# A change to a kernel

A Trainium2 kernel in Tile. Each change is traced through the code before it is run; then its result is given, and at the end why.

## The inputs

From the reference program:

~~~python
D_MODEL = 1024
BATCH = 1
SEQ = 512
DEPTH = 2
HEAD_DIM = 64
PLE_DIM = 256
GRID_W = 64
ROPE_THETA = 10000.0
RMS_EPS = 1e-6
D_FF = 2816
A_HEADS = 12
A_KV_HEADS = 4
A_GROUP = A_HEADS // A_KV_HEADS
A_RADIUS = 128
B_PAIRS = ((128, 1), (512, 4), (2048, 16))
B_SLOTS = 4
B_HEADS = B_SLOTS * len(B_PAIRS)
C_HEADS = D_MODEL // HEAD_DIM
NA_KH = 8
NA_KW = 16
A_Q = A_HEADS * HEAD_DIM
A_KV = A_KV_HEADS * HEAD_DIM
B_W = B_HEADS * HEAD_DIM
AB_IN = A_Q + 2 * A_KV + 3 * B_W
AB_OUT = A_Q + B_SLOTS * HEAD_DIM
C_IN = 3 * C_HEADS * HEAD_DIM
C_OUT = C_HEADS * HEAD_DIM
N_EVEN = (DEPTH + 1) // 2
N_ODD = DEPTH // 2
NEG_INF = -1e30
kernel_name = 'hybrid_banded_dilated_neighbourhood_encoder'
_drawn_inputs = setup_inputs
def setup_inputs(seed: int = 0) -> dict:
    key = jax.random.key(seed)
    ks = jax.random.split(key, 21)
    d = D_MODEL
    def nrm(k, shape, scale):
        return scale * jax.random.normal(k, shape, jnp.float32)
    def gain(k, shape):
        return 1.0 + 0.05 * jax.random.normal(k, shape, jnp.float32)
    return {
        'x': nrm(ks[0], (BATCH, SEQ, d), 1.0),
        'p': nrm(ks[1], (DEPTH, BATCH, SEQ, PLE_DIM), 1.0),
        'norm_ffn1': gain(ks[2], (DEPTH, d)),
        'ffn1_w_gate': nrm(ks[3], (DEPTH, d, D_FF), d ** -0.5),
        'ffn1_w_up': nrm(ks[4], (DEPTH, d, D_FF), d ** -0.5),
        'ffn1_w_down': nrm(ks[5], (DEPTH, D_FF, d), D_FF ** -0.5),
        'norm_mix': gain(ks[6], (DEPTH, d)),
        'w_in_ab': nrm(ks[7], (N_EVEN, d, AB_IN), d ** -0.5),
        'sink_a': nrm(ks[8], (N_EVEN, A_HEADS), 0.5),
        'w_out_ab': nrm(ks[9], (N_EVEN, AB_OUT, d), AB_OUT ** -0.5),
        'w_in_c': nrm(ks[10], (N_ODD, d, C_IN), d ** -0.5),
        'rpb_c': nrm(ks[11], (N_ODD, C_HEADS, 2 * NA_KH - 1, 2 * NA_KW - 1), 0.5),
        'w_out_c': nrm(ks[12], (N_ODD, C_OUT, d), C_OUT ** -0.5),
        'norm_ffn2': gain(ks[13], (DEPTH, d)),
        'ffn2_w_gate': nrm(ks[14], (DEPTH, d, D_FF), d ** -0.5),
        'ffn2_w_up': nrm(ks[15], (DEPTH, d, D_FF), d ** -0.5),
        'ffn2_w_down': nrm(ks[16], (DEPTH, D_FF, d), D_FF ** -0.5),
        'norm_ple': gain(ks[17], (DEPTH, d)),
        'w_ple_gate': nrm(ks[18], (DEPTH, d, d), d ** -0.5),
        'w_ple_proj': nrm(ks[19], (DEPTH, PLE_DIM, d), PLE_DIM ** -0.5),
        'norm_final': gain(ks[20], (d,)),
    }
def setup_inputs(seed=0):
    import zlib
    import numpy as np
    out = dict(_drawn_inputs(seed))
    spreads = {}
    factors = {'norm_mix': 4.055, 'sink_a': 8.0, 'norm_ple': 4.932}
    for name, (base, spread) in spreads.items():
        noise = np.random.default_rng([zlib.crc32(name.encode()), seed]).standard_normal(out[name].shape)
        drawn = base * np.exp(spread * noise) if base else spread * noise
        out[name] = __import__('jax').numpy.asarray(drawn.astype(out[name].dtype))
    for name, factor in factors.items():
        out[name] = (out[name] * factor).astype(out[name].dtype)
    return out
~~~

## The kernel

This version passes the check below. Parts that the changes do not touch are left out, as marked.

~~~python
from contextlib import ExitStack
import numpy as np
import concourse.bass as bass
import concourse.tile as tile
from concourse import mybir
from concourse._compat import with_exitstack
F32 = mybir.dt.float32
F32R = mybir.dt.float32r
BF16 = mybir.dt.bfloat16
AF = mybir.ActivationFunctionType
ALU = mybir.AluOpType
P = 128
T = 512
D = 1024
KC = D // P
DFF = 2816
NF = DFF // P
DEPTH = 2
HD = 64
GRID_W = 64
NA_KH, NA_KW = 8, 16
EPS = 1e-6
NEG = -1e30
NB = T // P
UNIT = 8 * P
N_NORM = 4 * DEPTH + 1
OPEN = 2
PART = .8
WARM = 12
FRONT = 4
FAST = range(5, NF)
SUMS = 0, 1, 2, 3
UP_AT = 3
LEAD = 6
ACTS = 62
TMPS = 8
WR = 5
RPB_W = 48
class Trunk:
    def __init__(self, ctx, tc, io):
        self.tc, self.nc, self.io = tc, tc.nc, io
        pool = lambda name, bufs, **kw: ctx.enter_context(tc.tile_pool(name=name, bufs=bufs, **kw))
        psum = bass.MemoryType.PSUM
        self.cp = pool("const", 1)
        self.sp = pool("small", 2)
        self.ap_ = pool("act", ACTS)
        self.tp = pool("tmp", TMPS)
        self.wr = pool("wraw", WR)
        self.wh = pool("whi", 4)
        self.wl = pool("wlo", 4)
        self.ps = pool("psmm", 3, space=psum)
        self.px = pool("pss", 2, space=psum)
        self.pt = pool("pst", 2, space=psum)
        self.po = pool("pso", 1, space=psum)
        self.dp = pool("dram", 1, space=bass.MemoryType.DRAM)
        self.n = 0
        self.ahead = []
        self.pinned = False
        self.open = {}
    def nm(self, s):
        self.n += 1
        return f"{s}_{self.n}"
    def tmp(self, dt=F32, shape=(P, T)):
        return self.tp.tile(list(shape), dt, tag="tmp", name=self.nm("tmp"))
    def act(self, dt=F32, shape=(P, T)):
        return self.ap_.tile(list(shape), dt, tag="act", name=self.nm("act"))
    def small(self, tag, shape, dt=F32, bufs=2):
        return self.sp.tile(list(shape), dt, tag=tag, name=self.nm(tag), bufs=bufs)
    def bank(self, pool=None, tag="mm"):
        pool = pool or self.ps
        return pool.tile([P, T], F32, tag=tag, name=self.nm(tag))
    def sbank(self):
        return self.bank(self.px, "sc")
    def tbank(self):
        return self.bank(self.pt, "tr")
    def obank(self):
        return self.bank(self.po, "ob")
    def setup(self):
        nc, io = self.nc, self.io
        self.gain = self.cp.tile([P, N_NORM, KC], F32, name="gain")
        nc.scalar.dma_start(self.gain, io["gain"])
        self.ident = self.cp.tile([P, P], F32, name="ident")
        self.ones = self.cp.tile([P, P], F32, name="ones")
        nc.vector.memset(self.ones, 1.0)
        self.mhalf = self.cp.tile([P, 8], F32, name="mhalf")
# ... lines 86 to 91 left out
        for _ in range(WARM):
            nc.tensor.matmul(bank, idle[:, 0:P], idle, start=True, stop=True)
        self.h, units = [], []
        w = io["gu1"][0, 0]
        q = UNIT // 4
        pieces = {0: ((0, 0, q), (0, q, 2 * q)), 1: ((0, 2 * q, UNIT),), UP_AT: ((1, 2 * q, UNIT), (1, 0, 2 * q))}
        self.begin_norm(0)
        self.pinned = True
        for n in range(KC + LEAD):
            if n < KC:
                self.h.append(self.act())
                nc.sync.dma_start(self.h[n], io["xT"][:, n, :])
            if n in (0, UP_AT):
                units.append(self.unit_tiles())
                nc.sync.dma_start(units[-1][0], w[:, :UNIT] if n else w[:, UNIT:])
            c = n - LEAD
            if c >= 0:
                last = self.norm_split(c)
                for j, a, b in pieces.get(c, ()):
                    self.split(*(y[:, a:b] for y in units[j]))
        self.pinned = False
        self.last = last
        self.ahead = [u[1:] for u in units]
        nc.sync.dma_start(self.ident, io["ident"])
    def put(self, ins):
        return self.tc.keep_in_program_order(ins) if self.pinned else ins
    def split(self, src, hi, lo, lo_eng=None):
        self.put(self.nc.scalar.activation(hi, src, AF.Copy))
        self.put((lo_eng or self.nc.vector).tensor_tensor(lo, src, hi.bitcast(F32), op=ALU.subtract))
    def lo_eng(self):
        self.turn = (self.turn + 1) % 3
        return self.nc.vector if self.turn else self.nc.gpsimd
    def unit_tiles(self):
        return (self.wr.tile([P, UNIT], F32, tag="wr", name=self.nm("wr")),
                self.wh.tile([P, UNIT], F32R, tag="wh", name=self.nm("wh")),
                self.wl.tile([P, UNIT], F32R, tag="wl", name=self.nm("wl")))
    def unit(self, src, cols=UNIT, lo_eng=None):
        nc = self.nc
        raw, hi, lo = self.unit_tiles()
        nc.sync.dma_start(raw[:, :cols], src)
        self.split(raw[:, :cols], hi[:, :cols], lo[:, :cols], lo_eng)
        return hi, lo
    def mm3(self, out, stat, mov, start, stop):
        mm = self.nc.tensor.matmul
        mm(out, stat[0], mov[0], start=start, stop=False)
        mm(out, stat[0], mov[1], start=False, stop=False)
        mm(out, stat[1], mov[0], start=False, stop=stop)
    def mm_unit(self, out, u, xs, start, stop):
        for i, x in enumerate(xs):
            w = (u[0][:, i * P:(i + 1) * P], u[1][:, i * P:(i + 1) * P])
            self.mm3(out, w, x, start and i == 0, stop and i == len(xs) - 1)
    def begin_norm(self, k):
        self.k = k
        self.xg = [None] * KC
        self.acc = self.rt = self.rc = None
    def norm_chunk(self, c):
        self.norm_split(c)
        self.norm_square(c)
    def norm_split(self, c):
        nc = self.nc
        h, g = self.h[c], self.gain[:, self.k, c:c + 1]
        if self.k < N_NORM - 1:
            hi, lo = self.act(F32R), self.act(F32R)
            ins = (self.put(nc.scalar.activation(hi, h, AF.Copy, scale=g)),
                   self.put(nc.vector.scalar_tensor_tensor(lo, h, g, hi.bitcast(F32), op0=ALU.mult, op1=ALU.subtract)))
            self.xg[c] = (hi, lo)
            return ins
    def norm_square(self, c):
        nc = self.nc
        sq = self.tmp() if c else self.small("ssq", [P, T], bufs=1)
        ins = nc.scalar.activation(sq, self.h[c], AF.Square)
        if self.k == 0:
            self.tc.keep_in_program_order(ins)
        if c == 0:
            self.acc = sq
        else:
            eng = nc.vector if c == KC - 1 or self.k == 0 else nc.gpsimd
            eng.tensor_tensor(self.acc, self.acc, sq, op=ALU.add)
    def stat(self, tag, cols):
        nc, n = self.nc, len(cols)
        ps = self.tbank()
        for i, x in enumerate(cols):
            nc.tensor.matmul(ps[:, i:i + 1], self.acc[:, x], self.ones[:, 0:1], start=True, stop=True)
        ms, r = self.small("ms", [P, NB]), self.small(tag, [P, NB])
        nc.vector.tensor_scalar(ms[:, :n], ps[:, :n], 1.0 / D, EPS, op0=ALU.mult, op1=ALU.add)
        nc.gpsimd.tensor_tensor(r[:, :n], ms[:, :n], self.mhalf[:, :n], op=ALU.pow)
        return r
    @property
    def rcol(self):
        if self.rc is None:
            self.rc = self.stat("rcol", [slice(i * P, (i + 1) * P) for i in range(NB)])
        return self.rc
    def spread(self, rcol):
        n = rcol.shape[-1]
        rp = self.tbank()[:, :n * P]
        for b in range(n):
            self.nc.tensor.transpose(rp[:, b * P:(b + 1) * P], rcol[:, b:b + 1].broadcast_to([P, P]), self.ident)
        return rp
    @property
    def R(self):
        if self.rt is None:
            self.rt = self.small("R", [P, T], bufs=1)
            self.nc.scalar.activation(self.rt, self.spread(self.rcol), AF.Copy)
        return self.rt
    def pair_front(self, w, m, first, ahead):
        nc = self.nc
        pgu = [self.bank(), self.sbank()]
        for j in range(2):
            u = self.ahead.pop(0) if self.ahead else self.unit(w[:, (1 - j) * UNIT:(2 - j) * UNIT])
            if not (first and m == 0):
                self.mm_pair(pgu[j], u, self.xg, j)
            elif j == 0:
                gate = u
            else:
                for k in range(KC):
                    self.mm_pair(pgu[0], gate, self.xg, 0, (k,))
                    if k >= UP_AT:
                        self.mm_pair(pgu[1], u, self.xg, 1, (k - UP_AT,))
                self.mm_pair(pgu[1], u, self.xg, 1, range(KC - UP_AT, KC))
            if j == 0 and m == 0 and not first:
                self.rcol
        if m == 0 and first:
            with ExitStack() as s:
                for ins in self.last:
                    s.enter_context(self.tc.issue_after(ins.ins))
                self.ahead = [self.unit(ahead[:, (1 - j) * UNIT:(2 - j) * UNIT]) for j in range(2)]
            for c in range(KC):
                self.norm_square(c)
        R = self.R
        t1, t2 = self.tmp(), self.tmp()
        nc.vector.tensor_tensor(t1, pgu[0], R, op=ALU.mult)
        nc.scalar.activation(t1, t1, AF.Silu)
        nc.vector.tensor_tensor(t2, pgu[1], R, op=ALU.mult)
        nc.vector.tensor_tensor(t2, t1, t2, op=ALU.mult)
        return t2
    def mm_pair(self, p, u, xs, j, ks=range(KC)):
        for k in ks:
            c = (k + KC // 2 * j) % KC * P
            self.mm3(p, (u[0][:, c:c + P], u[1][:, c:c + P]), xs[k], k == 0, k == KC - 1)
    def pair(self, w, y):
        nc = self.nc
        pgu = []
        for j in range(2):
            u = self.unit(w[:, (1 - j) * UNIT:(2 - j) * UNIT])
            p = self.sbank() if j else self.bank()
            self.mm_pair(p, u, y, j)
            pgu.append(p)
        t = self.tmp()
        nc.scalar.activation(t, pgu[0], AF.Silu)
        nc.vector.tensor_tensor(t, pgu[1], t, op=ALU.mult)
        return t
    def halves(self, c):
        nc, H = self.nc, T // 2
        v, out = [], []
        for k in (c, c + KC // 2):
            x = self.tmp()
            nc.vector.scalar_tensor_tensor(x, self.h[k], self.gain[:, self.k, k:k + 1], self.R, op0=ALU.mult, op1=ALU.mult)
            out.append(self.split_chunk(x, nc.vector))
            v += [x[:, :H], x[:, H:]]
        b11, b12, b21, b22 = v
        s, r = self.tmp(), self.tmp()
        t1, t2, t3, t4 = s[:, :H], s[:, H:], r[:, :H], r[:, H:]
        tt = nc.vector.tensor_tensor
        stt = nc.vector.scalar_tensor_tensor
        tt(t1, b11, b12, op=ALU.subtract)
        stt(t2, t1, -1.0, b22, op0=ALU.mult, op1=ALU.subtract)
        tt(t3, b22, b12, op=ALU.subtract)
        stt(t4, t2, -1.0, b21, op0=ALU.mult, op1=ALU.subtract)
        return (*out, [self.split_chunk(x, nc.vector) for x in (s, r)])
    def pair_fast(self, w, y, t):
        nc, H = self.nc, T // 2
        half, M = KC // 2, UNIT // 2
        ra, rs = [self.wr.tile([P, UNIT], F32, tag="wr", name=self.nm("wr")) for _ in range(2)]
        rb = self.tp.tile([P, T], F32, tag="rb", name=self.nm("rb"), bufs=2)
        dma = nc.sync.dma_start
        dma(rb, w[:, :M])
        dma(rs, w[:, M:M + UNIT])
        nc.gpsimd.dma_start(rs, w[:, :UNIT], accum_op=ALU.add)
        dma(ra, w[:, UNIT:])
        def parts(raw, n=UNIT):
            hi = self.wh.tile([P, UNIT], F32R, tag="wh", name=self.nm("wh"))
            lo = self.wl.tile([P, UNIT], F32R, tag="wl", name=self.nm("wl"))
            self.split(raw, hi[:, :n], lo[:, :n])
            return hi, lo
        tt = nc.vector.tensor_tensor
# ... lines 277 to 279 left out
        wr = parts(ra)
        l, r = slice(0, H), slice(H, T)
        ab, ed, cb = self.bank(), self.sbank(), self.obank()
        pa, pb, pc, pe, pd = ab[:, l], ab[:, r], cb[:, l], ed[:, l], ed[:, r]
        def product(out, w, off, xs, x, start, stop):
            for k in range(half):
                c = slice(off + k * P, off + (k + 1) * P)
                mm = nc.tensor.matmul
                mm(out, w[0][:, c], xs[k][0][:, x], start=start and k == 0, stop=False, skip_group_check=True)
                mm(out, w[0][:, c], xs[k][1][:, x], start=False, stop=False, skip_group_check=True)
                mm(out, w[1][:, c], xs[k][0][:, x], start=False, stop=stop and k == half - 1, skip_group_check=True)
        t12, t34 = [[t[k][j] for k in range(half)] for j in range(2)]
        gt, up, xy = self.tmp(), self.tmp(), self.tmp()
        product(pa, wa, 0, y[:half], l, True, False)
        product(pb, wa, M, y[half:], l, False, False)
        with self.tc.high_priority():
            copy = nc.scalar.activation(gt[:, l], pb, AF.Copy)
            tt(gt[:, l], pa, gt[:, l], op=ALU.add)
        with self.tc.issue_after(copy.ins):
            wb = parts(rb, M)
        product(pc, ws, M, t34, l, True, True)
        product(pd, ws, 0, t12, l, True, False)
        product(pa, wr, 0, t12, r, False, False)
        with self.tc.high_priority():
            nc.scalar.activation(xy[:, l], pa, AF.Copy)
        product(pe, wb, 0, t34, r, False, True)
        product(pa, wr, M, y[half:], r, False, True)
        tt(xy[:, r], pc, xy[:, l], op=ALU.add)
        two = lambda x: x.rearrange("p (a x) -> p a x", a=2)
        tt(two(up), two(ed), xy[:, r].unsqueeze(1).broadcast_to([P, 2, H]), op=ALU.add)
        nc.scalar.activation(gt[:, r], pa, AF.Copy)
        tt(gt[:, r], pd, gt[:, r], op=ALU.add)
        nc.scalar.activation(gt, gt, AF.Silu)
        nc.vector.scalar_tensor_tensor(gt, up, -1.0, gt, op0=ALU.mult, op1=ALU.mult)
        return gt
    def ffn(self, i, which, k_next):
        nc, io = self.nc, self.io
        gu, dn = io[f"gu{which}"], io[f"dn{which}"]
        first = i == 0 and which == 1
        a, y, t = [], [None] * KC, [None] * (KC // 2)
        if first:
            kept = io["xT"].rearrange("p c t -> c p t")
        else:
            kept = self.dp.tile([KC, P, T], F32, name=f"kept_{i}_{which}")
            for c in range(KC):
                nc.sync.dma_start(kept[c], self.h[c])
        for m in range(NF):
            if m < FRONT:
                r = self.pair_front(gu[i, m], m, first, gu[i, m + 1])
            elif m in FAST:
                r = self.pair_fast(gu[i, m], y, t)
            else:
                r = self.pair(gu[i, m], y)
            ah, al = self.act(F32R), self.act(F32R)
            self.split(r, ah, al)
            a.append((ah, al))
            for c, after in enumerate(SUMS):
                if m == after:
                    y[c], y[c + KC // 2], t[c] = self.halves(c)
        self.begin_norm(k_next)
        for m in range(KC):
            for c in range(m + 1 if m else 0, min(m + 2, KC)):
                self.h[c] = self.act()
                nc.sync.dma_start(self.h[c], kept[c])
            p = self.sbank() if m % 2 else self.bank()
            for s in range(0, NF, 8):
                e = min(NF, s + 8)
                u = self.unit(dn[i, m, :, s * P:e * P], (e - s) * P)
                self.mm_unit(p, u, a[s:e], s == 0, e == NF)
            h = self.h[m]
            nc.vector.scalar_tensor_tensor(h, p, 0.5, h, op0=ALU.mult, op1=ALU.add)
            self.norm_chunk(m)
    def project(self, src):
        u = self.unit(src, lo_eng=self.lo_eng())
        p = self.bank()
        self.mm_unit(p, u, self.xg, True, True)
        return p
    def stack_q(self, q):
        nc = self.nc
        out = []
        for hf in range(2):
            own, oth = slice(hf * HD, (hf + 1) * HD), slice((1 - hf) * HD, (2 - hf) * HD)
            t = self.act(F32R)
            nc.scalar.activation(t[own, :], q[own, :], AF.Copy)
            nc.vector.tensor_tensor(t[oth, :], q[own, :], t[own, :].bitcast(F32), op=ALU.subtract)
            out.append(t)
        return out
    def stack_k(self, k, low):
        nc = self.nc
        out = []
        for hf in range(2):
            own, oth = slice(hf * HD, (hf + 1) * HD), slice((1 - hf) * HD, (2 - hf) * HD)
            t = self.act(F32R)
            nc.scalar.activation(t[own, :], k[own, :], AF.Copy)
            nc.sync.dma_start(t[oth, :].bitcast(F32), t[own, :].bitcast(F32))
            nc.gpsimd.tensor_tensor(low[hf][own, :], k[own, :], t[own, :].bitcast(F32), op=ALU.subtract)
            out.append(t)
        return out
    def lows(self):
        out = []
        for hf in range(2):
            t = self.act(F32R)
            self.nc.gpsimd.memset(t[(1 - hf) * HD:(2 - hf) * HD, :].bitcast(F32), 0.0)
            out.append(t)
        return out
    def residues(self, v):
        out = []
        for r in range(4):
            if r % 2 == 0:
                two = self.act()
            t = two[:, r % 2 * 256:(r % 2 + 1) * 256]
            for b in range(NB):
                self.nc.sync.dma_start(t[b * 32:(b + 1) * 32, :], v[b][r::4, :])
            out.append(t)
        return out
    def project_v(self, src, view, rcol, parts=True):
        nc = self.nc
        banks = [self.bank(), self.bank()]
        ps = [banks[b // 2][:, b % 2 * 256:(b % 2 + 1) * 256] for b in range(NB)]
        for q in range(2):
            u = self.unit(src[:, q * UNIT:(q + 1) * UNIT], lo_eng=self.lo_eng())
            for kk in range(4):
                k = 4 * q + kk
                h, l = (x[:, kk * 256:(kk + 1) * 256] for x in u)
                for b in range(NB):
                    xh, xl = (view(x, b) for x in self.xg[k])
                    first, last = k == 0 and b % 2 == 0, k == KC - 1 and b % 2 == 1
                    nc.tensor.matmul(ps[b], xh, h, start=first, stop=False, skip_group_check=True)
                    nc.tensor.matmul(ps[b], xh, l, start=False, stop=False, skip_group_check=True)
                    nc.tensor.matmul(ps[b], xl, h, start=False, stop=last, skip_group_check=True)
        out = []
        for b in range(NB):
            r = rcol[:, b:b + 1]
            with self.tc.high_priority():
                if not parts:
                    v = self.act()[:, :256]
                    nc.scalar.activation(v, ps[b], AF.Copy, scale=r)
                else:
                    t = self.act(F32R)
                    v = t.rearrange("p (h x) -> p h x", h=4)
                    p = ps[b].rearrange("p (h x) -> p h x", h=4)
                    nc.scalar.activation(v[:, :, 0:HD], p, AF.Copy, scale=r)
                    nc.vector.scalar_tensor_tensor(v[:, :, HD:], p, r, v[:, :, 0:HD].bitcast(F32),
                                                   op0=ALU.mult, op1=ALU.subtract)
                    v = t
            out.append(v)
        return out
    def transposed(self, blocks):
        nc = self.nc
        n = len(blocks) * P
        t = self.tbank()
        for i, b in enumerate(blocks):
            nc.tensor.transpose(t[:, i * P:(i + 1) * P], b, self.ident)
        hi, lo = self.tmp(F32R), self.tmp(F32R)
        with self.tc.high_priority():
            self.split(t[:, :n], hi[:, :n], lo[:, :n])
        return hi[:, :n], lo[:, :n]
    def pv(self, out, v, p, start, stop):
        mm = self.nc.tensor.matmul
        mm(out, v, p[0], start=start, stop=False, skip_group_check=True)
        mm(out, v, p[1], start=False, stop=stop, skip_group_check=True)
    def windows_pv(self, o, es, vcol):
        for x in range(NB):
            qb = range(*self.window(x))
            blocks = []
            for b in qb:
                off = (x - self.window(b)[0]) * P
                blocks.append(es[b][:, off:off + P])
            hi, lo = self.transposed(blocks)
            self.pv(o[:, qb[0] * P:(qb[-1] + 1) * P], vcol(x), (hi, lo), x == 0, x == NB - 1)
    def out_part(self, w, m, mix, cs):
        if m not in self.open:
            self.open[m] = self.unit(w[m]), self.bank() if m < OPEN or m % 2 else self.sbank()
        u, p = self.open[m]
        for c in cs:
            ww = (u[0][:, c * P:(c + 1) * P], u[1][:, c * P:(c + 1) * P])
            self.mm3(p, ww, mix[c], c == 0, c == KC - 1)
        return p
    def out_proj(self, w, mix, done, k_next):
        nc = self.nc
        self.begin_norm(k_next)
        for m in range(KC):
            p = self.out_part(w, m, mix, range(done if m < OPEN else 0, KC))
            del self.open[m]
            nc.vector.tensor_tensor(self.h[m], p, self.h[m], op=ALU.add)
            self.norm_chunk(m)
    def rope(self, p, kind):
        nc = self.nc
        if self.cosr is None:
            self.cosr, self.sinr = self.act(), self.act()
            nc.vector.tensor_tensor(self.cosr, self.rot[0], self.R, op=ALU.mult)
            nc.vector.tensor_tensor(self.sinr, self.rot[1], self.R, op=ALU.mult)
        o, u = self.act(), self.tmp()
        if kind == "n":
            v = w = lambda x: x
        elif kind == "r":
            v, w = (lambda x: x.rearrange("p (r a) -> p a r", r=4)), (lambda x: x.rearrange("p (a r) -> p a r", r=4))
        else:
            v, w = (lambda x: x.rearrange("p (b r a) -> p b a r", b=NB, r=4)), (lambda x: x.rearrange("p (b a r) -> p b a r", b=NB, r=4))
        with self.tc.high_priority():
            nc.vector.tensor_tensor(v(u), w(p), w(self.sinr), op=ALU.mult)
            nc.vector.tensor_tensor(v(o), w(p), w(self.cosr), op=ALU.mult)
        for i in range(4):
            j = i ^ 1
            nc.gpsimd.dma_start(o[i * 32:(i + 1) * 32, :], u[j * 32:(j + 1) * 32, :], accum_op=ALU.add)
        return o
    def scores(self, q, k, hf, b, m):
        nc = self.nc
        lo, hi = self.window(b)
        n, off = (hi - lo) * P, (lo - b + 1) * P
        mask, st = m
        s = self.sbank()
        e = self.act()[:, :n]
        qq, kk = slice(b * P, (b + 1) * P), slice(lo * P, hi * P)
        for i in range(2):
            nc.tensor.matmul(s[:, :n], q[hf][:, qq], k[i][hf][:, kk], start=i == 0, stop=i == 1)
        nc.vector.tensor_tensor_reduce(e, s[:, :n], mask[:, off:off + n], op0=ALU.add, op1=ALU.max, scale=0.125,
                                       scalar=-3e38, accum_out=st)
        return e
    @staticmethod
    def window(b):
        return max(b - 1, 0), min(b + 2, NB)
    def ab(self, k_next):
        nc, io = self.nc, self.io
        cos, sin = self.act(), self.act()
        nc.sync.dma_start(cos, io["cos"])
        nc.sync.dma_start(sin, io["sin"])
        self.rot, self.cosr = (cos, sin), None
        m_a, m_b0, m_br = self.act(), self.act(), self.act()
        nc.sync.dma_start(m_a[:, :384], io["mask_a"])
        nc.sync.dma_start(m_b0[:, :384], io["mask_b0"])
        nc.sync.dma_start(m_br[:, :256], io["mask_br"])
        sink = self.small("sink", [P, 12])
        nc.sync.dma_start(sink, io["sink"].partition_broadcast(P))
        self.turn = 1
        mix = [None] * KC
        w = io["qk_ab"]
        nat = lambda x, b: x[:, b * P:(b + 1) * P]
        v = {}
        t = {}
        def proj(key, i, kind):
            return key, 1, lambda: t.__setitem__(key, self.rope(self.project(w[i]), kind))
        def proj_a(gp):
            def k_step():
                k, low = self.rope(self.project(w[12 + 4 * gp]), "n"), self.lows()
                t["ak", gp] = (self.stack_k(k, low), low)
            def q_step(j):
                t["aq", gp, j] = self.stack_q(self.rope(self.project(w[13 + 4 * gp + j]), "n"))
            return [(("ak", gp), 1, k_step)] + [(("aq", gp, j), 1, lambda j=j: q_step(j)) for j in range(3)]
        def proj_b(sp):
            def q_step():
                t["bq", sp, 0] = self.stack_q(self.rope(self.project(w[6 * sp]), "b"))
            def k_step():
                k, low = self.rope(self.project(w[6 * sp + 1]), "n"), self.lows()
                t["bk", sp, 0] = (self.stack_k(k, low), low)
            steps = [(("bk", sp, 0), 1, k_step), (("bq", sp, 0), 1, q_step)]
            for g in (1, 2):
                steps.append(proj(("bq", sp, g), 6 * sp + 2 * g, "r"))
                steps.append(proj(("bk", sp, g), 6 * sp + 2 * g + 1, "r"))
            return steps
        def proj_v(key, i):
            if i < 2:
                f = lambda: v.__setitem__(key, self.project_v(io["v_ab"][i], nat, self.rcol))
            else:
                f = lambda: v.__setitem__(key, self.residues(
                    self.project_v(io["v_ab"][i], nat, self.rcol, parts=False)))
            return [(key, 2.4, f)]
        a0, a1 = proj_a(0), proj_a(1)
        fill = (a0[:2] + proj_v("va", 0) + a0[2:] + a1 + proj_b(0) + proj_v("vb", 1) + proj_v(("vr", 0), 2)
                + proj_b(1) + proj_v(("vr", 1), 3))
        steps = (self.a_steps(0, t, v, m_a, sink, mix) + self.a_steps(1, t, v, m_a, sink, mix)
                 + self.b_steps(0, t, v, m_b0, m_br, mix) + self.b_steps(1, t, v, m_b0, m_br, mix))
        fill += [(("o", m), PART, lambda m=m: self.out_part(io["o_ab"], m, mix, range(6))) for m in range(OPEN)]
        self.weave(steps, fill, after={("o", 0): 26})
        self.out_proj(io["o_ab"], mix, 6, k_next)
    @staticmethod
    def weave(steps, fill, lead=1, after=()):
        by, after = {}, dict(after)
        for i, (needs, _, _) in enumerate(steps):
            for k in needs:
                by.setdefault(k, i)
        end = len(steps) + lead
        for i in range(len(fill) - 1, 0, -1):
            name, prev = fill[i][0], fill[i - 1][0]
            by[prev] = min(by.get(prev, end), by.get(name, end))
        total, work = sum(f[1] for f in fill), sum(s[1] for s in steps)
        n, done, past = 0, 0, 0
        for i, (_, weight, f) in enumerate(steps):
            while n < len(fill) and after.get(fill[n][0], 0) <= i and (
                    by.get(fill[n][0], end) <= i + lead or (done + fill[n][1]) * work <= past * total):
                done += fill[n][1]
                fill[n][2]()
                n += 1
            f()
            past += weight
        for _, _, f in fill[n:]:
            f()
    def split_chunk(self, raw, lo_eng=None):
        hi, lo = self.act(F32R), self.act(F32R)
        self.split(raw, hi, lo, lo_eng or self.nc.gpsimd)
        return hi, lo
    def a_steps(self, gp, t, v, m_a, sink, mix):
        heads = [(hf, j) for j in range(3) for hf in range(2)]
        es, raw = {}, {}
        def soft(hf, j):
            h = 6 * gp + 3 * hf + j
            es[hf, j] = self.a_soft(t["aq", gp, j], t["ak", gp], hf, sink[:, h:h + 1], m_a)
        def pv(hf, j):
            if hf == 0:
                raw[j] = self.act()
            g = 2 * gp + hf
            o = self.obank()
            self.windows_pv(o, es[hf, j], lambda x: v["va"][x][:, g * P:(g + 1) * P])
            self.half_sum(o, slice(hf * HD, (hf + 1) * HD), raw[j])
            if hf:
                mix[3 * gp + j] = self.split_chunk(raw[j])
        steps = []
        for i in range(len(heads) + 1):
            if i < len(heads):
                steps.append(([("ak", gp), ("aq", gp, heads[i][1])], 1, lambda h=heads[i]: soft(*h)))
            if i:
                steps.append((["va"], 1, lambda h=heads[i - 1]: pv(*h)))
        return steps
    def a_soft(self, q, k, hf, s, m_a):
        nc = self.nc
        st = self.small("st_a", [P, 5, NB])
        mx, neg, den, snk, rd = (st[:, i, :] for i in range(5))
        es = [self.scores(q, k, hf, b, (m_a, mx[:, b:b + 1])) for b in range(NB)]
        nc.vector.tensor_scalar(neg, mx, s, -1.0, op0=ALU.max, op1=ALU.mult)
        nc.vector.tensor_scalar(snk, neg, s, None, op0=ALU.add)
        nc.scalar.activation(snk, snk, AF.Exp)
        for b in range(NB):
# ... lines 612 to 616 left out
        return es
    def b_steps(self, sp, t, v, m_b0, m_br, mix):
        nc = self.nc
        c = {}
        def soft(hf):
# ... lines 622 to 628 left out
            for r in range(0, 4, 2):
                s = self.sbank()
                e = self.act()
                for i in range(2):
                    rr = slice((r + i) * P, (r + i + 1) * P)
                    for g in (1, 2):
                        nc.tensor.matmul(s[:, (2 * i + g - 1) * P:(2 * i + g) * P], t["bq", sp, g][rows, rr],
                                         t["bk", sp, g][rows, rr], start=True, stop=True)
                for i in range(2):
                    x = slice(2 * i * P, 2 * (i + 1) * P)
# ... lines 639 to 646 left out
        def merge():
# ... lines 648 to 655 left out
            nc.vector.tensor_tensor(zs, s0[:, :, 0], st[:, :, 0, 1], op=ALU.max)
            nc.vector.tensor_tensor(w[:, :, 0], s0[:, :, 0], zs, op=ALU.subtract)
            nc.vector.tensor_tensor(w[:, :, 1], st[:, :, 0, 1], zs, op=ALU.subtract)
            nc.scalar.activation(w, w, AF.Exp)
            nc.vector.tensor_tensor(z[:, :, 0], w[:, :, 0], s0[:, :, 1], op=ALU.mult)
# ... lines 661 to 673 left out
        def pv_r():
            o = self.obank()
            for r in range(4):
# ... lines 677 to 683 left out
                for hf in range(2):
                    for g in range(2):
                        i = h = 2 * hf + g
                        nc.tensor.matmul(o[hf * HD:(hf + 1) * HD, r * P:(r + 1) * P],
                                         v["vr", sp][r][:, h * HD:(h + 1) * HD], pt[:, i * P:(i + 1) * P],
                                         start=g == 0, stop=g == 1)
            c["x"] = self.tmp()
            nc.scalar.activation(c["x"], o, AF.Copy)
            c["raw"] = self.act()
        def pv_n(hf):
            s = 2 * sp + hf
            rows = slice(hf * HD, (hf + 1) * HD)
            o = self.obank()
            self.windows_pv(o, c["e0", hf], lambda x: v["vb"][x][:, s * P:(s + 1) * P])
            x0 = self.tmp()
            self.half_sum(o, rows, x0)
            dst = c["raw"][rows, :].rearrange("p (b a r) -> p b a r", b=NB, r=4)
            nc.vector.tensor_tensor(dst, x0[rows, :].rearrange("p (b r a) -> p b a r", b=NB, r=4),
                                    c["x"][rows, :].rearrange("p (r b a) -> p b a r", b=NB, r=4), op=ALU.add)
            if hf:
                mix[6 + sp] = self.split_chunk(c["raw"], nc.vector)
        qk = [(x, sp, g) for x in ("bq", "bk") for g in range(3)]
        return [(qk, 1.5, lambda: soft(0)), (qk, 1.5, lambda: soft(1)), ([], 2, merge),
                ([("vr", sp)], .7, pv_r), (["vb"], 1.2, lambda: pv_n(0)), ([], 1.2, lambda: pv_n(1))]
    def half_sum(self, o, rows, out):
        nc = self.nc
        t = self.tmp()
        with self.tc.high_priority():
            nc.scalar.activation(t[rows, :], o[HD:P, :], AF.Copy)
            nc.vector.tensor_tensor(out[rows, :], o[0:HD, :], t[rows, :], op=ALU.add)
    def c(self, k_next):
        nc, io = self.nc, self.io
        self.rcol
        sel = [[self.act(F32R) for _ in range(2)] for _ in range(2)]
        low = [[self.act(F32R) for _ in range(2)] for _ in range(2)]
        for hf in range(2):
            free = slice((1 - hf) * HD, (2 - hf) * HD)
            for name, dst in (("sel_c", sel), ("mask_c", low)):
                t = self.tmp()
                nc.sync.dma_start(t[free, :], io[name])
                for i in range(2):
                    nc.gpsimd.tensor_copy(dst[i][hf][free, :], t[free, :])
        pad = io["rpb"]
        nr = 2 * NA_KH - 1
        ud = self.dp.tile([NA_KW, 16, 2, nr, 16], F32, name="rpb_u")
        for c in range(NA_KW):
            for g in range(2):
                nc.sync.dma_start(ud[c, :, g], bass.AP(tensor=pad.tensor, offset=pad.offset + NA_KW - 1 - c + 16 * g,
                                                       ap=[[nr * RPB_W, 16], [RPB_W, nr], [1, 16]]))
        uh = ud.rearrange("c h g d r -> c (h g) (d r)")
        nat = lambda x, b: x[:, b * P:(b + 1) * P]
        self.turn = 1
        vs = [None] * 4
        mix, raw, qk, bias, es = [None] * KC, {}, {}, {}, {}
# ... lines 738 to 753 left out
        def proj_k(hp):
            p = self.project(io["qk_c"][2 * hp + 1])
            k = self.tmp()
            with self.tc.high_priority():
                nc.vector.tensor_tensor(k, p, self.R, op=ALU.mult)
            qk["k", hp] = self.stack_k(k, low[hp % 2])
        def soft(hp, hf):
            es[hp, hf] = self.c_soft(qk["q", hp][hf], sel[hp % 2][hf], qk["k", hp][hf], low[hp % 2][hf],
                                     bias[hp][:, hf * 256:(hf + 1) * 256])
        def pv(hp, hf):
            if hf == 0:
                raw[hp] = self.act()
            self.c_pv(2 * hp + hf, hf, es[hp, hf], vs, raw[hp])
        def parts(cs):
            for c in cs:
                mix[c] = self.split_chunk(raw[c], nc.vector if c % 2 else None)
        fill, steps = [], []
# ... lines 771 to 788 left out
        self.weave(steps, fill, lead=2, after={("o", 0): begin})
# ... lines 790 to 792 left out
    def q_pieces(q, *srcs):
        f = lambda a, b: [s[:, a, b] for s in srcs]
        lo, hi = slice(0, 8), slice(8, 16)
        return [(q[:, :, lo], f(slice(0, 32), hi)),
                (q[:, 0:24, hi], f(slice(8, 32), lo)),
                (q[:, 24:32, hi], f(slice(0, 8), lo))]
    def c_soft(self, q, sel, k, low, bias):
        nc = self.nc
        st = self.small("st_c", [P, 4, NB])
# ... lines 802 to 825 left out
        return es
    def c_pv(self, hd, hf, es, vs, raw):
        nc = self.nc
        rows = slice(hf * HD, (hf + 1) * HD)
# ... lines 830 to 849 left out
    def ple(self, i, k_next, regroup):
        nc, io = self.nc, self.io
# ... lines 852 to 857 left out
        for m in range(KC):
# ... lines 859 to 864 left out
            for x in (slice(0, T // 2), slice(T // 2, T)) if half else (slice(0, T),):
# ... lines 866 to 869 left out
                if m == 0:
                    R = self.R
# ... lines 872 to 888 left out
    def regrouped(self, *ab):
        new = self.act()
        nv = new.rearrange("p (j r c) -> p j r c", j=NB, c=16)
        a, b = (x.rearrange("p (r j c) -> p j r c", j=NB, c=16) for x in ab)
        lo, hi = slice(0, 8), slice(8, 16)
        for d, s in ((nv[:, :, :, hi], lambda x: x[:, :, :, lo]),
                     (nv[:, 1:, :, lo], lambda x: x[:, 0:NB - 1, :, hi]),
                     (nv[:, 0, :, lo], lambda x: x[:, NB - 1, :, hi])):
            self.nc.vector.tensor_tensor(d, s(a), s(b), op=ALU.add)
        return new
# ... lines 899 to 912 left out
    def finish(self, x, rcol):
        nc = self.nc
        rp = self.spread(rcol)
        n = x.stop - x.start
        for c in range(0, KC, 2):
            o = self.act()
            for i in range(2):
                g = self.gain[:, N_NORM - 1, c + i:c + i + 1]
                nc.vector.scalar_tensor_tensor(o[:, i * n:(i + 1) * n], self.h[c + i][:, x], g, rp,
                                               op0=ALU.mult, op1=ALU.mult)
            nc.sync.dma_start(self.io["out"][:, c:c + 2, x], o.rearrange("p (c t) -> p c t", c=2))
@with_exitstack
def encoder_trunk(ctx: ExitStack, tc: tile.TileContext, io: dict):
    t = Trunk(ctx, tc, io)
    t.setup()
    for i in range(DEPTH):
        t.ffn(i, 1, 4 * i + 1)
        if i % 2 == 0:
            t.ab(4 * i + 2)
        else:
            t.c(4 * i + 2)
        t.ffn(i, 2, 4 * i + 3)
        t.ple(i, 4 * i + 4, regroup=i == 0)
def _tiles(w):
    k, m = w.shape
    return w.reshape(k // P, P, m // P, P).transpose(2, 1, 0, 3).reshape(m // P, P, k)
def _pairs(g, u):
    g, u = _tiles(g), _tiles(u)
    return np.concatenate([u[:, :, D // 2:], u[:, :, :D // 2], g], axis=2)
def _rows(w):
    k, m = w.shape
    return w.reshape(k // P, P, m).transpose(1, 0, 2).reshape(P, k // P * m)
def _group_order():
    j, r, c = np.meshgrid(np.arange(4), np.arange(T // GRID_W), np.arange(16), indexing="ij")
    return (r * GRID_W + (16 * j - 8 + c) % GRID_W).reshape(-1)
# ... lines 948 to 950 left out
    j, first = np.arange(HD) % half, np.arange(HD) < half
# ... lines 952 to 994 left out
    qa, ka, va, qb, kb, vb = np.split(w, [768, 1024, 1280, 2048, 2816], axis=1)
# ... lines 996 to 1001 left out
    for gp in range(2):
# ... lines 1003 to 1009 left out
    a["o_ab"] = _tiles(np.concatenate(rows + [w_out_ab[0][768:]]))
# ... lines 1011 to 1020 left out
def kernel(**inputs):
# ... lines 1022 to 1025 left out
    io = {}
    for name, a in arrays.items():
        io[name[3:-5]] = nc.dram_tensor(name, a.shape, mybir.dt.from_np(a.dtype), kind="ExternalInput").ap()
    io["out"] = nc.dram_tensor("out_0_dram", (P, KC, T), F32, kind="ExternalOutput").ap()
# ... lines 1030 to 1037 left out
~~~

## The check

Each version is built for the chip and then run in the instruction-level simulator with its race detector on. The run must end, and the outputs must be finite and agree with the reference within bounds. A version can fail by a data race, a semaphore race, a deadlock, NaN or inf, wrong values, a read of memory that it has not written, or a refusal by the build. The simulator fills memory that was never written with NaN and refuses most reads of bytes that still belong to an earlier tile. Tile gives a tile its slot at its first write; tiles of one tag take their slots in the order in which the code first writes them, while other ready work may be reordered; a deadlock over slots is found when the kernel is built. The race detector takes semaphore waits and drains, with what follows from them, as order. Queue order serves between TensorE's matmuls and transposes, except in the row-tile case below; on another engine it does not order a compute instruction's write after an earlier compute instruction's read, whatever the distance. It also counts as data races, when nothing orders them, two engines on one PSUM bank and 32-partition quadrant, reads included; two matmuls from different row tiles of one tiling mode into one bank and quadrant; and two Pool instructions in which different Q7 cores both read or both write the same 16 partitions, the cores being counted from each operand's start partition. A wait on an engine's compute instruction covers its earlier compute instructions. Most reads of SBUF or PSUM bytes last written under another tensor's name are refused, padding included.

## Change 1, to the kernel above

~~~diff
--- before.py
+++ after.py
@@ -55,7 +55,7 @@
         self.dp = pool("dram", 1, space=bass.MemoryType.DRAM)
         self.n = 0
         self.ahead = []
-        self.pinned = False
+        self.pinned = self.alone = False
         self.open = {}
     def nm(self, s):
         self.n += 1
@@ -120,7 +120,7 @@
         self.put((lo_eng or self.nc.vector).tensor_tensor(lo, src, hi.bitcast(F32), op=ALU.subtract))
     def lo_eng(self):
         self.turn = (self.turn + 1) % 3
-        return self.nc.vector if self.turn else self.nc.gpsimd
+        return self.nc.vector if self.turn or self.alone else self.nc.gpsimd
     def unit_tiles(self):
         return (self.wr.tile([P, UNIT], F32, tag="wr", name=self.nm("wr")),
                 self.wh.tile([P, UNIT], F32R, tag="wh", name=self.nm("wh")),
@@ -135,11 +135,11 @@
         mm = self.nc.tensor.matmul
         mm(out, stat[0], mov[0], start=start, stop=False)
         mm(out, stat[0], mov[1], start=False, stop=False)
-        mm(out, stat[1], mov[0], start=False, stop=stop)
+        return mm(out, stat[1], mov[0], start=False, stop=stop)
     def mm_unit(self, out, u, xs, start, stop):
         for i, x in enumerate(xs):
             w = (u[0][:, i * P:(i + 1) * P], u[1][:, i * P:(i + 1) * P])
-            self.mm3(out, w, x, start and i == 0, stop and i == len(xs) - 1)
+            self.last_mm = self.mm3(out, w, x, start and i == 0, stop and i == len(xs) - 1)
     def begin_norm(self, k):
         self.k = k
         self.xg = [None] * KC
@@ -372,7 +372,8 @@
             t = self.act(F32R)
             nc.scalar.activation(t[own, :], k[own, :], AF.Copy)
             nc.sync.dma_start(t[oth, :].bitcast(F32), t[own, :].bitcast(F32))
-            nc.gpsimd.tensor_tensor(low[hf][own, :], k[own, :], t[own, :].bitcast(F32), op=ALU.subtract)
+            eng = nc.vector if self.alone else nc.gpsimd
+            eng.tensor_tensor(low[hf][own, :], k[own, :], t[own, :].bitcast(F32), op=ALU.subtract)
             out.append(t)
         return out
     def lows(self):
@@ -511,7 +512,7 @@
         nc.sync.dma_start(m_br[:, :256], io["mask_br"])
         sink = self.small("sink", [P, 12])
         nc.sync.dma_start(sink, io["sink"].partition_broadcast(P))
-        self.turn = 1
+        self.turn, self.alone = 1, True
         mix = [None] * KC
         w = io["qk_ab"]
         nat = lambda x, b: x[:, b * P:(b + 1) * P]
@@ -520,11 +521,18 @@
         def proj(key, i, kind):
             return key, 1, lambda: t.__setitem__(key, self.rope(self.project(w[i]), kind))
         def proj_a(gp):
-            def k_step():
-                k, low = self.rope(self.project(w[12 + 4 * gp]), "n"), self.lows()
+            def k_step(p=None):
+                k, low = self.rope(p or self.project(w[12 + 4 * gp]), "n"), self.lows()
                 t["ak", gp] = (self.stack_k(k, low), low)
-            def q_step(j):
-                t["aq", gp, j] = self.stack_q(self.rope(self.project(w[13 + 4 * gp + j]), "n"))
+            def q_step(j, p=None):
+                t["aq", gp, j] = self.stack_q(self.rope(p or self.project(w[13 + 4 * gp + j]), "n"))
+            if gp == 0:
+                p = [self.project(w[12 + i]) for i in range(2)]
+                with self.tc.issue_after(self.last_mm.ins):
+                    self.R
+                k_step(p[0])
+                q_step(0, p[1])
+                return [(("aq", gp, j), 1, lambda j=j: q_step(j)) for j in (1, 2)]
             return [(("ak", gp), 1, k_step)] + [(("aq", gp, j), 1, lambda j=j: q_step(j)) for j in range(3)]
         def proj_b(sp):
             def q_step():
@@ -545,12 +553,20 @@
                     self.project_v(io["v_ab"][i], nat, self.rcol, parts=False)))
             return [(key, 2.4, f)]
         a0, a1 = proj_a(0), proj_a(1)
-        fill = (a0[:2] + proj_v("va", 0) + a0[2:] + a1 + proj_b(0) + proj_v("vb", 1) + proj_v(("vr", 0), 2)
+        fill = (proj_v("va", 0) + a0 + a1 + proj_b(0) + proj_v("vb", 1) + proj_v(("vr", 0), 2)
                 + proj_b(1) + proj_v(("vr", 1), 3))
         steps = (self.a_steps(0, t, v, m_a, sink, mix) + self.a_steps(1, t, v, m_a, sink, mix)
                  + self.b_steps(0, t, v, m_b0, m_br, mix) + self.b_steps(1, t, v, m_b0, m_br, mix))
         fill += [(("o", m), PART, lambda m=m: self.out_part(io["o_ab"], m, mix, range(6))) for m in range(OPEN)]
-        self.weave(steps, fill, after={("o", 0): 26})
+        for _ in range(2):
+            fill.pop(0)[2]()
+        first = steps[0][2]
+        def behind():
+            with self.tc.issue_after(self.last_mm.ins):
+                first()
+        steps[0] = steps[0][0], steps[0][1], behind
+        self.weave(steps, fill, lead=1, after={("o", 0): 26})
+        self.alone = False
         self.out_proj(io["o_ab"], mix, 6, k_next)
     @staticmethod
     def weave(steps, fill, lead=1, after=()):
@@ -592,7 +608,7 @@
             self.windows_pv(o, es[hf, j], lambda x: v["va"][x][:, g * P:(g + 1) * P])
             self.half_sum(o, slice(hf * HD, (hf + 1) * HD), raw[j])
             if hf:
-                mix[3 * gp + j] = self.split_chunk(raw[j])
+                mix[3 * gp + j] = self.split_chunk(raw[j], self.nc.vector)
         steps = []
         for i in range(len(heads) + 1):
             if i < len(heads):
~~~

### Trace

**1. The hunks in the diff's order.**
- `__init__`: adds the flag `alone = False`.
- `lo_eng`: always VectorE while `alone`.
- `mm3` returns its last matmul, and `mm_unit` keeps it in `last_mm`.
- `stack_k`: the subtract into `low[hf][own]` goes to VectorE while `alone`.
- `ab`: `alone = True`. `proj_a(0)` projects two units at once (two "mm" banks), forms R under `issue_after`, then runs `k_step` and `q_step(0)`.
- `fill`: va, then the two aq steps left of a0, then the rest. The first two are popped and run before `weave`, and `steps[0]` is wrapped in `behind`.
- `a_steps`: `split_chunk` of raw goes to VectorE.

**2. Are the engine moves legal?** The new `stack_k` instruction has both SBUF inputs and its output at `own`, one start quadrant, so neither the VectorE quadrant rule nor PSUM is involved. Its k bytes come from `rope`, its t bytes from the ScalarE copy, and the other half of `low` from the memset in `lows()`. The lo subtract of `unit` and `split_chunk` also starts every operand at partition 0. Closed.

**3. Can `issue_after` make a cycle?** R traces the `stat` matmuls and the transposes on TensorE after `last_mm` of the second projection. That projection needs only xg and weights, and p[0] and p[1] take two of three "mm" banks. The edge runs forward in program order. `behind` reads `last_mm` when called; at i=0 it is the last matmul of the aq(0,1) projection, traced before. The edges close without a cycle. `p or self.project(...)` tests a tile's truth; p[0] and p[1] are tiles of nonzero shape, and no printed line gives their truth value a different meaning.

**4. Are the steps' keys ready?** `a_steps` step 0 needs ak0 and aq00, filled inside `proj_a(0)`. soft(0,1) at step 3 needs aq01, the second pop. pv(0,0) at step 2 needs va, the first pop. `weave` tolerates keys absent from `fill`. Closed.

**5. What does popping do to the pace of `weave`?** The fill left weighs 1 + 4 + 6 + 2.4 + 2.4 + 6 + 2.4 + 1.6 = 25.8. The work is 24 + 2·8.1 = 40.2. `done` starts at 0 although 5.4 of the old weight is already spent, so the projections run ahead of the old schedule.
- First trips: aq02 needs 40.2 ≤ past·25.8, so i=2; ak1 at i=4; aq10 at 5; aq11 at 7; aq12 at 8.
- Middle: bk00 at 10, bq00 at 11, bq01 at 13, bk01 at 15, bq02 at 16, bk02 at 18.
- vb: (11 + 2.4)·40.2 = 538.7 ≤ 21·25.8 = 541.8, so i=21, before step 21, soft(1,2) of gp 1.

Old total 31.2: vb needed (16.4 + 2.4)·40.2 ≤ past·31.2, past ≥ 24.2, so i=25, after every a step. Question: do the 62 "act" slots still suffice?

**6. "act" tiles that cannot be freed at step 21, new schedule.**
- h: 8. xg: 16, read until vr1 at i=32.
- cosr, sinr: 2, read by later ropes. m_a, m_b0, m_br: 3.
- va: 4, read by pv(1,2) at step 23.
- mix: gp 0 gives 3 pairs, gp 1 has j=0 and j=1 done (steps 16 and 20): 5 pairs, 10 tiles.
- ak1: `scores` reads `k[i][hf]`, so the hf=0 tiles are free after soft(0,2); 2 remain. aq12: 1 remains.
- bk00: stack 2 and low 2. bq00: 2. bq01, bk01, bq02, bk02: 4. Together 10.
- vb: 4, since `project_v` with parts makes `t = self.act(F32R)` per block.

The sum is 8+16+2+3+4+10+2+1+10+4 = 60. soft(1,2) then takes four more through `e = self.act()` in `scores`. All four must exist together, because `neg` is formed from `mx` over all NB blocks, and pv reads them only later. That makes 64 against `ACTS = 62`.

**7. Can other ready work free two slots?** The es tiles of soft(0,2) are not counted: the transposes of pv(0,2) need only tbank, tmp and obank, so they may run ahead and free them. Its raw tile is first written after the es tiles and is not counted either. For the rest:
- ak1 and aq12 at hf=1 wait for soft(1,2)'s scores. Those go through two "sc" banks, emptied by writing e.
- va and m_a wait for that same soft, or the pv after it.
- b0's tiles wait for its soft steps, whose score tiles are first written later in the tag.
- xg waits for vr1, behind ropes that need later "act" tiles.
- mix and h wait for `out_proj`.

First writes within the tag keep code order, so none of these can pass the third e. Nothing frees a slot.

**8. Does the same count fit the passing version?** At its step 21 neither vb nor bk02 exists yet, so 60 − 5 + 4 = 59, which fits. Its soft(1) of b0 at step 25: 8+16+2+2 (m_b0, m_br), mix 12, b0's tiles 7, vb 4 give 51. Soft(0)'s tiles appear to be 6, and four new e make 61. Lines 622 to 628 are left out, so that figure is partial, but it agrees with a limit of 62. In the new schedule step 17 (soft 1,1) stays within 62: 29+4+ak1 4+aq11 1+aq12 2+mix 8+b0 9+es 4 = 61. Step 19 is 29+4+4+2+8+10+raw 1+es 4 = 62, less an hf=0 ak pair already unneeded only afterwards, which just fits. Step 21 is then the first shortfall.

**9. Remaining places.** `alone` returns to False before `out_proj`, so `c` keeps its engines. The `split_chunk` of raw on VectorE writes fresh tiles. No shape or index changes feed a wrong value.

**10. Forecast.** The engine moves and the `issue_after` edges hold. The certain fault is the pace: vb's four tiles arrive before the last a soft, which raises the tiles that must coexist to 64 in 62 slots, with every release behind a first write that is itself waiting. The build should find a deadlock over "act" slots.

Verdict before the run: it deadlocks (chance of passing: 10 in 100).

### Result

The version deadlocked.

~~~text
DeadlockException: Deadlock detected!
Tile rb_1452_7617 (needed by I-7618, InstDMACopy from kernel.py::267) is waiting for a slot of tag 'rb' of pool 'tmp' (bufs=2); all of that tag's slots are held by rb_1414_7361, rb_1433_7489.
Tile sc_1057_5640 (needed by I-5642, InstMatmult from kernel.py::496) is waiting for a slot of tag 'sc' of pool 'pss' (bufs=2); all of that tag's slots are held by sc_1053_5630, sc_1055_5635.
Tile act_1051_5620 (needed by I-5621, InstDMACopy from kernel.py::393) is waiting for a slot of tag 'act' of pool 'act' (bufs=62); all of that tag's slots are held by act_1022_5442, act_1023_5443, act_1027_5449, act_1029_5454, act_1031_5459, act_1033_5464, act_1035_5469, act_1037_5477, act_1046_5603, act_1047_5605, act_1048_5607, act_1049_5609, act_1050_5611, act_471_2845, act_472_2847, act_483_2935, act_484_2936, act_486_2941, act_497_3029, act_498_3030, act_500_3036, act_511_3124, act_512_3125, act_514_3131, act_525_3219, act_526_3220, act_528_3226, act_539_3314, act_540_3315, act_542_3321,  [cut]
Tile mm_1123_5971 (needed by I-5972, InstMatmult from kernel.py::136) is waiting for a slot of tag 'mm' of pool 'psmm' (bufs=3); all of that tag's slots are held by mm_1068_5681, mm_1083_5795, mm_1102_5888.
Tile wh_1188_6280 (needed by I-6283, InstActivation from kernel.py::119) is waiting for a slot of tag 'wh' of pool 'whi' (bufs=4); all of that tag's slots are held by wh_1121_5966, wh_1127_6005, wh_1133_6044, wh_1185_6226.
Tile wr_1272_6717 (needed by I-6720, InstDMACopy from kernel.py::131) is waiting for a slot of tag 'wr' of pool 'wraw' (bufs=5); all of that tag's slots are held by wr_1187_6279, wr_1227_6514, wr_1248_6587, wr_1258_6639, wr_1265_6678.
If the tiles on a line above must be live at the same time, raise bufs= for their tag or give some of them another tag.
  line 1046, in kernel: with tile.TileContext(nc) as tc:
~~~

## Trying a fix

Tile act_1051, needed by line 393, is the second `two` in `residues` of `("vr", 0)`; act_1046 to act_1049 are its `v` tiles and act_1050 the first `two`. So this is weave step 25, later than step 6 placed it, though the pace is at fault. The popped fills leave `total` 25.8: vr0 needs 15.8 · 40.2 ≤ 25.5 · 25.8, true at 25. Held there: h and xg 24, cosr and sinr 2, masks 2, mix 12, b0 operands 7, vb 4, soft(0)'s six (act_1027 to act_1037), then five: 62. The list is cut; this is a recount. Those six likely wait for `merge`, behind soft(1). This repair counts the 5.4 already projected, restoring 31.2, which delays vb too; pinning vr0 alone would leave vb early.

~~~diff
--- before.py
+++ after.py
@@ -559,4 +559,5 @@
                  + self.b_steps(0, t, v, m_b0, m_br, mix) + self.b_steps(1, t, v, m_b0, m_br, mix))
         fill += [(("o", m), PART, lambda m=m: self.out_part(io["o_ab"], m, mix, range(6))) for m in range(OPEN)]
+        spent = 2 + sum(f[1] for f in fill[:2])
         for _ in range(2):
             fill.pop(0)[2]()
@@ -566,9 +567,9 @@
                 first()
         steps[0] = steps[0][0], steps[0][1], behind
-        self.weave(steps, fill, lead=1, after={("o", 0): 26})
+        self.weave(steps, fill, lead=1, after={("o", 0): 26}, spent=spent)
         self.alone = False
         self.out_proj(io["o_ab"], mix, 6, k_next)
     @staticmethod
-    def weave(steps, fill, lead=1, after=()):
+    def weave(steps, fill, lead=1, after=(), spent=0):
         by, after = {}, dict(after)
         for i, (needs, _, _) in enumerate(steps):
@@ -579,6 +580,6 @@
             name, prev = fill[i][0], fill[i - 1][0]
             by[prev] = min(by.get(prev, end), by.get(name, end))
-        total, work = sum(f[1] for f in fill), sum(s[1] for s in steps)
-        n, done, past = 0, 0, 0
+        total, work = spent + sum(f[1] for f in fill), sum(s[1] for s in steps)
+        n, done, past = 0, spent, 0
         for i, (_, weight, f) in enumerate(steps):
             while n < len(fill) and after.get(fill[n][0], 0) <= i and (
~~~

With `done` starting at 5.4 and `total` 31.2, every remaining fill returns to its step in the passing version: vb at 25, vr0 at 26, after soft(1) has released b0's operands. There the count is 56 plus six, exactly 62. The early projections, `issue_after` edges and VectorE moves stay, and `c` keeps `spent=0`. The risk is a race or another ordering cycle that the deadlock hid, since the detector has not yet run on them; the slot count itself leaves no spare. Chance of passing: 84 in 100.

The patched version passed the check.

The run confirms that restoring the pace of `weave` removes the deadlock, in the simulator and not on a chip. The patch cures the fault and keeps the early projections, VectorE moves and `issue_after` edges; it gives up only the later projections' running ahead. The forecast's "exactly 62" was not measured: it takes six tiles for each b0 soft, whose lines 622 to 628 are left out. That the first six wait for `merge` also rests on left-out lines, 661 to 673. No other printed place needs mending; `c` pops nothing at a printed line.

## Why change 1 failed

The rule, from the check, is that a tag's first writes keep code order, so an entry's place in `weave` fixes who waits for whom. Before the change the pace test asked past ≥ 27.3 of `("vr", 0)`. The deadline alone placed it, at i=26, after `soft(1)` had read the last b0 operands. Its copies then freed the four v tiles in turn.

On a chip. The build stops while the instructions are being ordered, so no program exists and nothing reaches a chip.

The trace in hindsight. Right deadlock and tag, but the wrong place. Step 5 decided it: taking entries out before `weave` makes the projections run ahead. It stopped at vb and never computed `vr0`. Step 8's "Step 21 is then the first shortfall" is false: tiles first written after it already hold slots in the message. Step 6's "64 against `ACTS = 62`", step 7's "Nothing frees a slot" and step 10's "64 in 62" fail with it. By the printed lines the sum of 60 is right before `soft(1,2)`, but three of those tiles need not coexist with all four e. The first two e take slots 61 and 62 and empty both "sc" banks. The scores of blocks 2 and 3 then run without any new "act" tile, and they are the last readers of ak1's two tiles and aq12's one, so those slots are free before the third e needs one. Step 8's figure for the passing kernel leaned on left-out lines. The engine moves and edges of steps 2 to 4 stand in the patched version, which passed.

To carry over. When fill entries are taken out ahead of a pacing loop, recompute the trip at which every remaining entry lands, to the last one, and count the slots at each, including the tiles an entry needs before it can release its own inputs.
